# A change to a kernel

A Trainium2 kernel in raw Bass. Each change is traced through the code before it is run; then its result is given, and at the end why.

## The inputs

From the reference program:

~~~python
D_MODEL = 1024
BATCH = 1
SEQ = 256
DEPTH = 2
N_A_LAYERS = DEPTH // 2
N_B_LAYERS = DEPTH - N_A_LAYERS
Q_BLOCK = 128
NEG_INF = -1e30
NORM_EPS = 1e-6
NSA_HEADS = 16
NSA_GROUPS = 4
NSA_HPG = NSA_HEADS // NSA_GROUPS
NSA_DH = 64
CMP_BLOCK = 32
CMP_STRIDE = 16
CMP_HIDDEN = 256
SLC_BLOCK = 64
SLC_TOP = 16
WINDOW = 512
FORCE_SCORE = 1e4
NSA_IN_WIDTH = NSA_HEADS * NSA_DH + 6 * NSA_GROUPS * NSA_DH + 3 * NSA_HEADS
MLA_HEADS = 8
QK_NOPE = 128
QK_ROPE = 64
MLA_V = 128
Q_LORA = 384
KV_LORA = 256
ROPE_THETA = 10000.0
FFN_HIDDEN = -(-8 * D_MODEL // (3 * 256)) * 256
_gather_bg = jax.vmap(jax.vmap(lambda src, idx: src[idx]))
N_MIXERS = 2
D_FF = 2816
CONV_WIDTH = 31
N_HEADS = 8
HEAD_DIM = 64
QK_WIDTH = N_HEADS * 2 * HEAD_DIM
V_WIDTH = N_HEADS * 2 * HEAD_DIM
RMS_EPS = 1e-6
SUBLN_EPS = 1e-5
LN_EPS = 1e-5
N_CONV_LAYERS = (DEPTH + 1) // 2
N_ATTN_LAYERS = DEPTH // 2
_drawn_inputs = setup_inputs
def setup_inputs(seed=0):
    out = dict(first_inputs(seed))
    for name, value in second_inputs(seed + 1).items():
        if name != "x":
            out[name + "_2"] = value
    return out
def setup_inputs(seed=0):
    import zlib
    import numpy as np
    out = dict(_drawn_inputs(seed))
    spreads = {}
    factors = {'a_attn_norm': 3.271,
     'a_q_norm': 7.081,
     'a_kcmp_norm': 8.0,
     'a_kslc_norm': 8.0,
     'a_kwin_norm': 8.0,
     'a_cmp_pos_k': 8.0,
     'a_cmp_pos_v': 4.598,
     'a_cmp_k_b1': 8.0,
     'a_cmp_v_b1': 8.0,
     'kv_norm': 7.716,
     'kv_c_norm': 7.987,
     'kv_k_norm': 8.0,
     'b_attn_norm': 8.0,
     'b_q_a_norm': 8.0,
     'b_q_norm': 8.0,
     'conv_b_pw1_2': 21.299,
     'conv_ln_b_2': 22.686,
     'attn_lambda_q1_2': 30.94,
     'attn_subln_g_2': 21.968,
     'ffn_norm_pre_2': 6.706,
     'ffn_norm_post_2': 8.0,
     'mix_norm_pre_2': 4.996,
     'mix_norm_post_2': 6.871,
     'conv_b_dw_2': 8.0,
     'conv_ln_g_2': 8.0,
     'conv_b_pw2_2': 8.0,
     'attn_lambda_q2_2': 8.0,
     'attn_lambda_k2_2': 8.0}
    for name, (base, spread) in spreads.items():
        noise = np.random.default_rng([zlib.crc32(name.encode()), seed]).standard_normal(out[name].shape)
        drawn = base * np.exp(spread * noise) if base else spread * noise
        out[name] = jnp.asarray(drawn.astype(out[name].dtype))
    for name, factor in factors.items():
        out[name] = (out[name] * factor).astype(out[name].dtype)
    return out
~~~

## The kernel

This version passes the check below. Parts that the changes do not touch are left out, as marked.

~~~python
from contextlib import ExitStack
import numpy as np
import concourse.bass as bass
from concourse import mybir
ALU = mybir.AluOpType
ACT = mybir.ActivationFunctionType
F32 = mybir.dt.float32
F32R = mybir.dt.float32r
AX = mybir.AxisListType.X
P = 128
T = 256
NT = T // P
D = 1024
# ... lines 14 to 17 left out
H1, G1, DH = 16, 4, 64
CMP_BLOCK, CMP_STRIDE, CMP_HIDDEN = 32, 16, 256
NCMP = (T - CMP_BLOCK) // CMP_STRIDE + 1
GJ = G1 * NCMP
IN_W = H1 * DH + 6 * G1 * DH + 3 * H1
COL_KC, COL_VC, COL_KS, COL_VS, COL_KW, COL_VW, COL_G = (H1 * DH + i * G1 * DH for i in range(7))
H2, NOPE, ROPE, VD = 8, 128, 64, 128
QL, KVL = 384, 256
# ... lines 26 to 31 stand in the diff
GROUP = P // STACK
SHIFTS = -(-TAPS // STACK)
# ... lines 34 to 40 left out
U_IN, U_CMP, U_OUT, U_F1 = 0, 7, 10, 13
U_KVA, U_QA, U_KVB, U_QB, U_MO, U_F2 = 35, 36, 37, 39, 41, 44
U_F3, U_PW1, U_PW2, U_F4, U_F5 = 66, 88, 94, 97, 119
U_QKV, U_WO, U_F6, U_END = 141, 149, 152, 174
# ... lines 45 to 51 stand in the diff
for _n, _w in COLS:
    CO[_n] = _at
    _at += _w
NCOLS = _at
RO = {"kpe": 0, "qpe": 64, "lambda": 128}
# ... lines 57 to 63 stand in the diff
NORM = 62
NKEEP = KO["biasc"]
SLOPES1 = [float(np.float32(2.0) ** np.float32(-8.0 * (h + 1) / H1)) for h in range(H1)]
# ... lines 67 to 82 left out
def projection_plan():
    plan, last, flip, eva, evd = {}, {}, 0, 0, 0
    for u in sorted(STEPS):
# ... lines 86 to 91 left out
        before = max([last.get(b, -1) for row in banks for b in row])
# ... lines 93 to 95 left out
        plan[u] = (banks, before, eva, evd)
        for row in banks:
# ... lines 98 to 104 stand in the diff
RD, _at = {}, 0
for _n, _w in ROUNDS:
    RD[_n] = _at
# ... lines 108 to 121 left out
        _at += _w
FUNITS = [U_F1, U_F2, U_F3, U_F4, U_F5, U_F6]
# ... lines 124 to 129 stand in the diff
    if kind == "mla":
        return [(0, 0), (1, 0), (1, 1)]
    return [(0, 0), (0, 1)]
def build(nc, stream, cols_d, rows_d, wide_d, taps_d, x_d, const_d, out_d):
    ctx = ExitStack()
    with ctx:
        def sb(name, shape, dt=F32):
            return ctx.enter_context(nc.sbuf_tensor(name, shape, dt))
# ... lines 138 to 143 left out
        xn = sb("xn", [P, NT, D])
        hthi = sb("hthi", [P, DC, T], F32R)
        htlo = sb("htlo", [P, DC, T], F32R)
        proj = sb("proj", [P, 7168])
        tr = sb("tr", [P, 8192])
        att = sb("att", [P, 3072])
# ... lines 150 to 152 left out
        cols = sb("cols", [P, NCOLS])
# ... lines 154 to 156 left out
        ss = sb("ss", [P, 64])
        std = sb("std", [P, 64])
        rs = sb("rs", [P, 64])
# ... lines 160 to 166 stand in the diff
        lam = sb("lam", [P, 8])
        lamt = sb("lamt", [P, 128])
        sgain = sb("sgain", [P, 1])
        rb = sb("rb", [P, T])
        extra = sb("extra", [P, STACK * UPITCH])
        bank = [ctx.enter_context(nc.psum_tensor(f"bank{i}", [P, 512], F32)) for i in range(8)]
        acc, tp, gub = bank[0:4], bank[4:6], bank[6:8]
        ident = const[:, KO["ident"]:KO["ident"] + P]
# ... lines 175 to 177 left out
        biasc = wide[:, :, :].rearrange("p a n -> p (a n)")[:, 0:NCONST - NKEEP]
        p1 = proj[:, 0:NT * IN_W].rearrange("p (t n) -> p t n", t=NT)
# ... lines 180 to 194 left out
        diff_o = proj[:, 0:NT * D].rearrange("p (t n) -> p t n", t=NT)
        qT = tr[:, 0:2048].rearrange("p (c n) -> p c n", c=8)
        kz = tr[:, 2048:6144].rearrange("p (m g n) -> p m g n", m=2, g=8)
# ... lines 198 to 209 stand in the diff
        kT2 = tr[:, 2048:4096].rearrange("p (c n) -> p c n", c=8)
        qpe = att[:, 0:1024].rearrange("p (t h n) -> p t h n", t=NT, h=H2)
        qpT = tr[:, 4096:5120].rearrange("p (c n) -> p c n", c=4)
# ... lines 213 to 241 left out
        s_tr = sem("transposed")
        s_tf = [sem("transpose_bank_taken_0"), sem("transpose_bank_taken_1")]
# ... lines 244 to 254 left out
        s_tap, s_gtd = sem("tap_weights_loaded"), sem("gated_stored")
        s_stk = [sem(f"stacked_{i}") for i in range(SLOTS)]
# ... lines 257 to 263 stand in the diff
            "conv_std", "lny_ready", "conv_hi", "conv_lo",
            "lam_sum", "lam_exp", "sub_ready")}
        plan = projection_plan()
        block = ctx.enter_context(nc.Block())
        def pw1_ready(eng, u, m, c):
            if m == 0:
                eng.wait_ge(s_pw, sum(1 for w in PW1 for mm, q in enumerate(w) if mm == 0 and q % 2 and q <= 2 * c + 1))
# ... lines 271 to 275 left out
        def _(sp):
# ... lines 277 to 279 left out
            sp.dma_start(cols[:, :], cols_d).then_inc(s_ldc, 16)
# ... lines 281 to 285 left out
            sp.dma_start(biasc, const_d[:, NKEEP:NCONST]).then_inc(s_ldbc, 16)
# ... lines 287 to 338 left out
        def _(act):
            n = dict(own=0, thi=0)
            def own(ins):
                n["own"] += 1
                ins.then_inc(s_act, 1)
                act.wait_ge(s_act, n["own"])
            def hi_a(u, i=0):
                s = u % 2
                act.wait_ge(s_lda[s], i * 16 + 16 * (u // 2 + 1))
                if u >= 2:
                    act.wait_ge(s_usea, i * 2 + (u - 1))
                nc.scalar.activation(whi[:, s, 0:UA], raw[:, s, 0:UA], ACT.Copy).then_inc(s_hia, 1)
            def hi_b(u, i=0):
# ... lines 352 to 355 left out
                nc.scalar.activation(whi[:, s, UA:UNIT], raw[:, s, UA:UNIT], ACT.Copy).then_inc(s_hib, 1)
            def step(u, dst=None, m=None, first=False):
# ... lines 358 to 361 left out
                if dst is not None:
# ... lines 363 to 366 left out
                    for j, (c, w) in enumerate(STEPS[u][2]):
                        ins = nc.scalar.activation(dst(0, u, c, w), acc[banks[0][j]][:, 0:w], ACT.Copy,
                                                   scale=1.0 if m is None else rs[:, NORM:NORM + 1])
# ... lines 370 to 377 left out
            def sqrt_table():
                nc.scalar.activation(lam[:, 6:7], ident[:, 0:1], ACT.Sqrt)
# ... lines 380 to 386 stand in the diff
                for t in range(NT):
                    if m == 0:
# ... lines 389 to 394 left out
            def operand(name, chunks, free, after_first=None, out=hthi):
                if free:
                    act.wait_ge(s_useb, free)
                for a in range(0, len(chunks), 2):
# ... lines 399 to 401 left out
                    act.wait_ge(s_tr, r + 1)
                    for j, (dst, gain) in enumerate(chunks[a:a + 2]):
                        ins = nc.scalar.activation(out[:, dst, :], tp[r % 2][:, j * T:(j + 1) * T], ACT.Copy,
                                                   scale=1.0 if gain is None else gain)
# ... lines 406 to 432 left out
            def mixer_out(first):
                for w in range(3):
# ... lines 435 to 442 left out
                    for t in range(NT):
                        at = 8 + 3 * t + w
                        ins = nc.scalar.activation(junk[2 * w + t][:, 0:STEPS[u][2][0][1]], m_out[:, t, sl], ACT.Square,
                                                   accum_out=ss[:, at:at + 1])
                    ins.then_inc(s_eva, 1)
# ... lines 448 to 454 stand in the diff
                    if kind == "nsa" and i % 4 == 3:
                        act.wait_ge(s_pv, g + 1)
                        nc.scalar.activation(hthi[:, i // 4, :], gub[(i // 4) % 2][:, 0:T], ACT.Copy).then_inc(s_oh, 1)
                    if kind == "mla":
                        act.wait_ge(s_pv, g + 1)
                        nc.scalar.activation(hthi[:, i, :], gub[i % 2][:, 0:T], ACT.Copy).then_inc(s_oh, 1)
                    if kind == "diff":
                        act.wait_ge(s_pv, g + 1)
                        first = pw[:, g % 2, 4 * (g // 2 % 2):4 * (g // 2 % 2) + 1]
                        nc.scalar.activation(diff_o[:, i % 2, (i // 2) * P:(i // 2 + 1) * P], gub[g % 2][:, 0:P], ACT.Copy,
                                             scale=first)
                        at = (i % 2) * H3 + i // 2
                        nc.scalar.activation(xflat[:, i * P:(i + 1) * P], gub[g % 2][:, 0:P], ACT.Square, scale=first,
                                             accum_out=ss[:, at:at + 1])\
                            .then_inc(s_od, 1)
                        if i == cnt - 2:
                            sqrt_table()
                for i in range(cnt + LAG):
                    if i >= LAG:
                        post(i - LAG)
# ... lines 475 to 481 stand in the diff
                                                       scale=1.0 if kind == "nsa" else -1.0,
                                                       bias=nmax[:, g % 2, b:b + 1],
# ... lines 484 to 495 stand in the diff
            operand("op_attn", [(c, col("attn_norm", c)) for c in range(DC)], 0)
            for u in range(U_IN, U_IN + 7):
                step(u, lambda t, u, c, w: p1[:, t, (u - U_IN) * PITCH + c:(u - U_IN) * PITCH + c + w], 0, u == U_IN)
                if u == U_IN + 4:
                    r = RD["kcvc"] + 1
                    act.wait_ge(s_tr, r + 1)
# ... lines 502 to 505 left out
                    ins.then_inc(s_tf[r % 2], 1)
# ... lines 507 to 519 left out
            for v in range(2):
                act.wait_ge(s_usea, U_CMP + 2 + v)
                act.wait_ge(ev["ss1_ready"], 1)
                ins = nc.scalar.activation(hx[:, v * T:(v + 1) * T], acc[2 + v][0:GJ, 0:CMP_HIDDEN], ACT.Copy)
            ins.then_inc(ev["hx_ready"], 1)
            sqrt("qk1", 48, DH, EPS)
            r = RD["hx"]
            act.wait_ge(s_tr, r + 1)
# ... lines 528 to 530 left out
            ins.then_inc(s_tf[r % 2], 1)
            act.wait_ge(ev["gelu_in"], 1)
            nc.scalar.activation(att[:, 480:720], att[:, 240:480], ACT.Sigmoid, scale=2 * 0.7978845608028654)\
# ... lines 534 to 543 stand in the diff
                ins = nc.scalar.activation(kcz[m * 64:(m + 1) * 64, m, :], tp[r % 2][m * 64:(m + 1) * 64, 0:GJ], ACT.Copy,
# ... lines 545 to 576 stand in the diff
            operand("op_f1", [(c, col("ffn_norm", c)) for c in range(DC)], U_F1)
# ... lines 578 to 642 left out
            for r in range(4):
                rr = RD["k2"] + r
                act.wait_ge(s_tr, rr + 1)
                nc.scalar.activation(kT2[:, 2 * r:2 * r + 2, :], tp[rr % 2][:, :].rearrange("p (a n) -> p a n", a=2),
                                     ACT.Copy, scale=col("knope")).then_inc(s_tf[rr % 2], 1)
            for r in range(2):
                rr = RD["kpe"] + r
                act.wait_ge(s_tr, rr + 1)
                nc.scalar.activation(kpT[:, 2 * r:2 * r + 2, :], tp[rr % 2][:, :].rearrange("p (a n) -> p a n", a=2),
                                     ACT.Copy).then_inc(s_tf[rr % 2], 1)
# ... lines 653 to 737 left out
        def _(pe):
# ... lines 739 to 742 left out
            def bank_free(r):
                if r >= 2:
                    pe.wait_ge(s_tf[r % 2], r // 2)
# ... lines 746 to 748 left out
            def rounds(name, cnt, per, blocks, first=0, spare=0):
                for q in range(cnt):
                    r = RD[name] + first + q
                    bank_free(r)
                    for j, (rows_out, width, src) in enumerate(blocks(q)):
                        ins = nc.tensor.transpose(tp[r % 2][0:rows_out, j * per:j * per + width], src,
                                                  const[0:width, KO["ident"]:KO["ident"] + width])
                    ins.then_inc(s_tr, 1)
                    busy(spare)
# ... lines 758 to 788 left out
            def taken(name, cnt):
                last = RD[name] + cnt - 1
                for r in (last - 1, last):
                    pe.wait_ge(s_tf[r % 2], r // 2 + 1)
# ... lines 793 to 852 left out
            def gate_up(f, c, i=0, halfway=None):
                s, b = (f + c) % 2, c % 2
                pe.wait_ge(s_loa, i * 2 + (f + c + 1))
                for half in range(2):
                    for k in range(DC):
                        if halfway is not None and half == 0 and k == DC // 2:
                            halfway()
                        at = half * 1024 + k * P
# ... lines 861 to 890 left out
            def down_prev(f, fi, i):
# ... lines 892 to 894 left out
                for t in range(NT):
                    for j in range(2):
                        lhs, sl = slice(t * P, (t + 1) * P), slice(UA + j * 512, UA + (j + 1) * 512)
                        for a, w in ((hidhi, whi), (hidhi, wlo), (hidlo, whi)):
# ... lines 899 to 905 stand in the diff
                    if g >= 4:
# ... lines 907 to 922 left out
                    else:
                        h, t = i // 2, i % 2
                        for m in range(2):
                            ins = nc.tensor.matmul(b[:, m * T:(m + 1) * T], qT[:, h, t * P:(t + 1) * P], kz[:, m, h, :],
# ... lines 927 to 933 stand in the diff
                        ins = nc.tensor.transpose(tp[r % 2][:, j * P:(j + 1) * P], s_pr[:, g % 2, br, k * P:(k + 1) * P],
# ... lines 935 to 941 stand in the diff
                        return s_pt[:, g % 2, j * P:(j + 1) * P]
                    if kind == "nsa":
                        h, t = i // 2, i % 2
# ... lines 945 to 951 stand in the diff
                    elif kind == "mla":
# ... lines 953 to 957 left out
                    else:
# ... lines 959 to 961 left out
                        for k in range(NT):
                            ins = nc.tensor.matmul(gub[g % 2][:, 0:P], pt(k), p3[:, k, 2048 + h * P:2048 + (h + 1) * P],
                                                   start=k == 0, stop=k == NT - 1)
# ... lines 965 to 975 stand in the diff
            step(U_IN, ready=x_operand("op_attn", 0))
# ... lines 977 to 986 left out
            for w in range(3):
                u = U_CMP + w
                s = u % 2
                for m in range(12 if w < 2 else 8):
# ... lines 991 to 999 left out
                    at = slice(m * CMP_HIDDEN, (m + 1) * CMP_HIDDEN)
# ... lines 1001 to 1006 left out
                if w < 2:
# ... lines 1008 to 1041 stand in the diff
            ffn(0, 1)
            step(U_KVA, ready=x_operand("op_kv", 2))
# ... lines 1044 to 1156 left out
        def _(dve):
            n = dict(own=0)
            V = nc.vector
            def own(ins):
                n["own"] += 1
                ins.then_inc(s_dve, 1)
                dve.wait_ge(s_dve, n["own"])
            def lo_a(u, i=0):
                s = u % 2
                dve.wait_ge(s_hia, i * 2 + (u + 1))
                V.tensor_tensor(wlo[:, s, 0:UA], raw[:, s, 0:UA], whi[:, s, 0:UA].bitcast(F32), ALU.subtract)\
                    .then_inc(s_loa, 1)
# ... lines 1169 to 1204 left out
            def rstd(name, cnt, r=P, at=0):
                dve.wait_ge(s_std, RSTD[name] + 1)
                V.reciprocal(rs[0:r, at:at + cnt], std[0:r, at:at + cnt]).then_inc(s_rs, 1)
                dve.wait_ge(s_rs, RSTD[name] + 1)
# ... lines 1209 to 1228 left out
            def ffn(fi, m):
                f = FUNITS[fi]
                def chunk(j, i=0, first=False):
# ... lines 1232 to 1241 left out
                    V.tensor_tensor(hidf[:, j, :], sg[:, j, :], gu[:, j, T:2 * T], ALU.mult).then_inc(s_hf, 1)
# ... lines 1243 to 1253 left out
            def add_ffn(f):
                for j in range(2):
                    for t in range(NT):
# ... lines 1257 to 1261 left out
                        V.tensor_tensor(x[:, t, sl], x[:, t, sl], acc[2 * t + j][:, :], ALU.add).then_inc(s_x, 1)
            def post_ffn(k, row):
                done = 4 * [0, None, 1, 2, None, 3][k]
                def gained(n_):
                    t, j = n_ % 2, n_ // 2
                    sl = slice(j * 512, (j + 1) * 512)
                    V.scalar_tensor_tensor(out=xn[:, t, sl], in0=acc[2 * t + j][:, :], scalar=0.5, in1=wide[:, row % 2, sl],
                                           op0=ALU.mult, op1=ALU.mult).then_inc(s_fg, 1)
# ... lines 1270 to 1274 left out
                V.tensor_tensor(ss[:, 0:2], ss[:, 8:12].rearrange("p (t j) -> p t j", j=2)[:, :, 0],
                                ss[:, 8:12].rearrange("p (t j) -> p t j", j=2)[:, :, 1], ALU.add).then_inc(s_phs, 1)
# ... lines 1277 to 1282 left out
                for j in range(2):
                    for t in range(NT):
                        add_scaled(t, slice(j * 512, (j + 1) * 512)).then_inc(s_x, 1)
# ... lines 1286 to 1294 left out
            def add_second_half(k):
                dve.wait_ge(s_fg, POST_BASE[k] + POST_PIECES[k])
                for t in range(NT):
                    add_scaled(t, slice(512, 1024)).then_inc(s_x, 1)
            def mixer_out(first, k, row, bias=None):
# ... lines 1300 to 1321 left out
                    gained(w)
                dve.wait_ge(s_eva, plan[first + 2][2])
# ... lines 1324 to 1330 stand in the diff
                    dve.wait_ge(s_sco, g + 1)
                    if g >= 2:
# ... lines 1333 to 1336 left out
                    if kind == "mla":
                        mask = const[:, KO["mask"]:KO["mask"] + 512].rearrange("p (t n) -> p t n", t=2)
                        for b in range(2):
                            at, nk = 16 + 8 * b + i, P * (b + 1)
# ... lines 1341 to 1356 left out
                def probs(i):
# ... lines 1358 to 1361 left out
                    at = 4 * (g // 2 % 2) if kind == "diff" else 0
# ... lines 1363 to 1388 left out
                for i in range(cnt + LAG):
                    if i < cnt:
# ... lines 1391 to 1396 stand in the diff
            dve.wait_ge(s_ldc, 16)
            operand("op_attn", [(c, col("attn_norm", c)) for c in range(DC)])
            def blocks():
                dve.wait_ge(s_tf[(RD["kcvc"] + 1) % 2], (RD["kcvc"] + 1) // 2 + 1)
                for v in range(2):
                    for half in range(2):
                        src = kc2[:, v, :, :, :].rearrange("p a b n -> p (a b) n").rearrange("p g (j c r) -> p g j c r", c=8, r=2)
                        src = src[:, :, half:half + NCMP, :, 0].rearrange("p g j c -> p c g j")
                        at = (v * 16 + half * 8) * GJ
                        pos = cols[:, CO["pos"] + v * 16 + half * 8:CO["pos"] + v * 16 + half * 8 + 8]
# ... lines 1407 to 1409 left out
            for u in range(U_IN, U_IN + 7):
                step(u, lambda t, u, c, w: p1[:, t, (u - U_IN) * PITCH + c:(u - U_IN) * PITCH + c + w], 0, u == U_IN,
                     blocks if u == U_IN + 5 else None)
                if u == U_IN + 4:
                    r = RD["kcvc"]
                    dve.wait_ge(s_tr, r + 1)
# ... lines 1416 to 1419 left out
                    ins.then_inc(s_tf[r % 2], 1)
                    dve.wait_ge(s_tf[r % 2], r // 2 + 1)
            for v in range(2):
                h = slice(v * 16 * GJ, (v + 1) * 16 * GJ)
                own(V.tensor_copy(blkhi[:, h], blk[:, h]))
                V.tensor_tensor(blklo[:, h], blk[:, h], blkhi[:, h].bitcast(F32), ALU.subtract).then_inc(ev["blk_ready"], 1)
# ... lines 1426 to 1432 left out
            V.tensor_reduce(ss[:, 0:48], att[:, 0:3072].rearrange("p (a n) -> p a n", n=DH), AX, ALU.add)\
                .then_inc(ev["ss1_ready"], 1)
# ... lines 1435 to 1456 stand in the diff
                    src = p1[:, t, c:c + 256].rearrange("p (g n) -> p g n", g=G1)
                    r = rs[:, 24 * t + 16 + 4 * b:24 * t + 20 + 4 * b].unsqueeze(2).to_broadcast([P, G1, DH])
# ... lines 1459 to 1483 stand in the diff
                pv = pr_cmp[t].rearrange("p (h n) -> p h n", h=H1)
                dve.wait_ge(ev[f"ce{t}"], 1)
                own(V.tensor_reduce(cst[:, 1, :], pv, AX, ALU.add))
                own(V.reciprocal(cst[:, 2, :], cst[:, 1, :]))
                own(V.scalar_tensor_tensor(out=cst[:, 3, :], in0=cst[:, 2, :],
# ... lines 1489 to 1497 stand in the diff
            add_ffn(U_F1)
# ... lines 1499 to 1519 left out
            cos, sin = (const[:, KO[n_]:KO[n_] + ROPE].rearrange("p (t n) -> p t n", t=NT) for n_ in ("cos", "sin"))
# ... lines 1521 to 1581 left out
            for r in range(4):
                rr = RD["q2"] + r
                dve.wait_ge(s_tr, rr + 1)
                V.tensor_scalar(qT[:, 2 * r:2 * r + 2, :], tp[rr % 2][:, :].rearrange("p (a n) -> p a n", a=2),
                                col("qnope"), None, ALU.mult).then_inc(s_tf[rr % 2], 1)
            for r in range(2):
                rr = RD["qpe"] + r
                dve.wait_ge(s_tr, rr + 1)
                V.tensor_copy(qpT[:, 2 * r:2 * r + 2, :], tp[rr % 2][:, :].rearrange("p (a n) -> p a n", a=2))\
                    .then_inc(s_tf[rr % 2], 1)
# ... lines 1592 to 1648 left out
            V.tensor_reduce(lam[:, 0:2], lamt[:, :].rearrange("p (a n) -> p a n", a=2), AX, ALU.add).then_inc(ev["lam_sum"], 1)
            def q3_copies(first):
                for r in (first, first + 1):
                    rr = RD["q3"] + r
                    dve.wait_ge(s_tr, rr + 1)
# ... lines 1654 to 1656 left out
                    ins.then_inc(s_tf[rr % 2], 1)
# ... lines 1658 to 1724 left out
def lay_cols(a):
# ... lines 1726 to 1729 left out
    parts = {
        "attn_norm": v(a["a_attn_norm"]), "kv_norm": v(a["kv_norm"]), "b_attn_norm": v(a["b_attn_norm"]),
# ... lines 1732 to 1737 stand in the diff
        "kv_c_norm": v(a["kv_c_norm"]), "q_a_norm": v(a["b_q_a_norm"]),
        "knope": a["kv_k_norm"][:NOPE, None], "qnope": a["b_q_norm"][0, :NOPE, None],
# ... lines 1740 to 1742 left out
    return np.ascontiguousarray(np.concatenate([parts[n] for n, _ in COLS], 1))
# ... lines 1744 to 1756 left out
def shape_constants():
    f = np.float32
    tok, key = np.arange(T), np.arange(T)
    allowed = key[None, :] <= tok[:, None]
    dist = (key[None, :] - tok[:, None]).astype(f)
    def tiles(m):
# ... lines 1763 to 1772 stand in the diff
        "ident": np.eye(P, dtype=f), "ones": np.full((P, P), f(1.0 / D)),
        "causal": tiles(np.where(allowed, dist, f(-1e32))), "mask": tiles(np.where(allowed, f(0), f(-1e30))),
        "dist": tiles(np.abs(dist)), "biasc": tiles(biasc.reshape(T, -1)),
        "valid": tiles((tok >= CMP_BLOCK - 1).astype(f)[:, None]), "cos": tiles(np.cos(ang)), "sin": tiles(np.sin(ang)),
# ... lines 1777 to 1796 left out
~~~

## The check

Each version is built for the chip and then run in the instruction-level simulator with its race detector on. The run must end, and the outputs must be finite and agree with the reference within bounds. A version can fail by a data race, a semaphore race, a deadlock, NaN or inf, wrong values, a read of memory that it has not written, or a refusal by the build. The simulator fills memory that was never written with NaN and refuses most reads of bytes that still belong to an earlier tile.

## Change 1, to the kernel above

~~~diff
--- before.py
+++ after.py
@@ -26,6 +26,7 @@
 QK = NOPE + ROPE
 FF = 2816
 FC = FF // P
+HPG = H1 // G1
 TAPS = 31
 PAD = (TAPS - 1) // 2
 STACK = 4
@@ -45,7 +46,7 @@
 UNITS = U_END + 2
 COLS = [("attn_norm", 8), ("kv_norm", 8), ("b_attn_norm", 8), ("ffn_norm", 16), ("ffn_pre", 32),
         ("mix_pre", 16), ("q_norm", 1), ("kcmp_norm", 1), ("kslc_norm", 1), ("kwin_norm", 1),
-        ("b1", 4), ("pos", 32), ("w2", 256), ("kv_c_norm", 2), ("q_a_norm", 3), ("knope", 1),
+        ("b1", 4), ("pick", HPG), ("pos", 32), ("w2", 256), ("kv_c_norm", 2), ("q_a_norm", 3), ("knope", 1),
         ("qnope", 1), ("b_pw1", 16), ("ln_g", 8), ("ln_b", 8), ("b_dw", 8),
         ("subln", 1)]
 CO, _at = {}, 0
@@ -57,7 +58,7 @@
 NROWS = 128 + 4 * 64
 KO, _at = {}, 0
 for _n, _w in (("ident", 128), ("ones", 128), ("causal", 512), ("mask", 512), ("dist", 512),
-               ("valid", 2), ("cos", 64), ("sin", 64), ("biasc", 2 * H1 * GJ)):
+               ("valid", 2), ("cos", 64), ("sin", 64), ("biasc", 2 * H1 * NCMP)):
     KO[_n] = _at
     _at += _w
 NCONST = _at
@@ -98,7 +99,7 @@
             for b in row:
                 last[b] = u
     return plan
-ROUNDS = [("op_attn", 4), ("kcvc", 2), ("hx", 1), ("q1", 4), ("kcmp", 1), ("k1", 4), ("pc0", 4), ("pc1", 4), ("nsa", 2 * H1),
+ROUNDS = [("op_attn", 4), ("kcvc", 2), ("hx", 1), ("q1", 4), ("kcmp", 1), ("k1", 2), ("pc0", 1), ("pc1", 1), ("nsa", 2 * H1 + 2),
           ("op_f1", 4), ("r_f1", 1), ("op_kv", 4), ("op_bq", 4), ("op_ckv", 1), ("op_qa", 2), ("k2", 4),
           ("kpe", 2), ("q2", 4), ("qpe", 2), ("mla", H2), ("op_f2", 4), ("r_f2", 1), ("op_f3", 4), ("r_f3", 1), ("op_conv", 4), ("r_conv", 1), ("op_f4", 4), ("r_f4", 1),
           ("op_f5", 4), ("r_f5", 1), ("op_qkv", 4), ("q3", 4), ("k3", 4), ("diff", 2 * H3), ("op_wo", 4), ("op_f6", 4), ("r_f6", 1)]
@@ -124,6 +125,12 @@
 POST_PIECES = [4, 3, 4, 4, 3, 4]
 POST_BASE = [sum(POST_PIECES[:k]) for k in range(6)]
 AFTER_POST = (5, 6, 7, 8, 9)
+K1_GROUPS = [(0, 1), (4, 5), (2, 3), (6, 7)]
+K1_ITEM = 4
+def k1_round(r):
+    return RD["k1"] + r if r < 2 else RD["nsa"] + K1_ITEM + r - 2
+def item_round(kind, i):
+    return RD[kind] + i + (2 if kind == "nsa" and i >= K1_ITEM else 0)
 def item_blocks(kind, i):
     if kind == "nsa":
         return [(b, k) for b in range(2) for k in range(i % 2 + 1)]
@@ -160,7 +167,6 @@
         nmax = sb("nmax", [P, 2, 16])
         lsum = sb("lsum", [P, 2, 16])
         pw = sb("pw", [P, 2, 16])
-        vcmp = sb("vcmp", [GJ, DH])
         kcd = sb("kcd", [GJ, 2, DH])
         kcz = sb("kcz", [P, 2, GJ])
         cst = sb("cst", [P, 4, H1])
@@ -198,12 +204,14 @@
         sq1 = att[:, 0:NT * 24 * 64].rearrange("p (t n) -> p t n", t=NT)
         blk = tr[:, 6144:6144 + 1920]
         kd = tr[:, 6144:8192].rearrange("p (t g d n) -> p t g d n", t=NT, g=8, d=2)
-        pct = [xn[0:GJ, :, :].rearrange("p t n -> p (t n)").rearrange("p (h n) -> p h n", h=H1),
-               tr[0:GJ, 6144:8192].rearrange("p (h n) -> p h n", h=H1)]
+        pct = [xn[0:GJ, 0, t * 512:(t + 1) * 512].rearrange("p (g n) -> p g n", g=G1) for t in range(NT)]
+        hid_k = att[:, 720:840].rearrange("p (a n) -> p a n", a=2)
+        hid_v = att[:, 1536:2016].rearrange("p (a g n) -> p a g n", a=2, g=G1)
+        vz = xn[0:GJ, 1, :].rearrange("p (g h n) -> p g h n", g=G1, h=HPG)
         kc2 = xn[:, :, :].rearrange("p t n -> p (t n)").rearrange("p (v a b n) -> p v a b n", v=2, a=2, b=2)
         hx = att[0:GJ, 1024:1536]
-        sc_cmp = [att[:, 0:H1 * GJ], proj[:, NT * IN_W:NT * IN_W + H1 * GJ]]
-        pr_cmp = [att[:, 1024:1024 + H1 * GJ], att[:, 2048:2048 + H1 * GJ]]
+        sc_cmp = [att[:, 0:H1 * NCMP], proj[:, NT * IN_W:NT * IN_W + H1 * NCMP]]
+        pr_cmp = [att[:, 1024:1024 + H1 * NCMP], att[:, 2048:2048 + H1 * NCMP]]
         xflat = xn[:, :, :].rearrange("p t n -> p (t n)")
         blkhi = hthi[:, :, :].rearrange("p c n -> p (c n)")[:, 0:1920]
         blklo = htlo[:, :, :].rearrange("p c n -> p (c n)")[:, 0:1920]
@@ -257,7 +265,7 @@
         s_dw, s_cc = sem("chunk_convolved"), sem("chunk_biased")
         ev = {name: sem(name) for name in (
             "blk_ready", "sq1_ready", "ss1_ready", "qn_ready", "kd_ready",
-            "hx_ready", "gelu_in", "gelu_sig", "gelu_ready", "w2_done", "kcd_ready",
+            "hx_ready", "vz_ready", "gelu_in", "gelu_sig", "gelu_ready", "w2_done", "kcd_ready",
             "gates_ready", "cs0", "cs1", "cm0", "cm1", "ce0", "ce1", "cp0", "cp1", "kz_zeroed",
             "ckv_ready", "qa_ready", "k2_sq", "k2_ss", "q2_sq", "q2_ss", "k2n_ready", "q2n_ready", "kpe_ready",
             "qpe_ready", "mean_done", "centred", "sq_ready", "var_done",
@@ -380,7 +388,7 @@
             def sqrt(name, cnt, dim, eps, at=0):
                 if RSTD[name] >= 1:
                     act.wait_ge(s_rs, RSTD[name])
-                r = vcmp.shape[0] if name == "kcmp" else P
+                r = GJ if name == "kcmp" else P
                 nc.scalar.activation(std[0:r, at:at + cnt], ss[0:r, at:at + cnt], ACT.Sqrt,
                                      scale=1.0 / dim, bias=eps).then_inc(s_std, 1)
             def norm(m):
@@ -448,7 +456,7 @@
             def post_mixer(k):
                 act.wait_ge(s_phs, k + 1)
                 sqrt(f"post{k}", 2, D, EPS)
-            def attention(kind):
+            def attention(kind, besides={}):
                 base, cnt = ITEM0[kind], NITEM[kind]
                 def post(i):
                     g = base + i
@@ -475,7 +483,7 @@
                     g = base + i
                     if i < cnt:
                         act.wait_ge(s_bia, g + 1)
-                        act.wait_ge(s_tr, RD[kind] + max(i - 1, 0))
+                        act.wait_ge(s_tr, item_round(kind, i - 2) + 1 if i >= 2 else RD[kind])
                         for b in range(2):
                             nk = {"nsa": P * (i % 2 + 1), "mla": P * (b + 1), "diff": T}[kind]
                             ins = nc.scalar.activation(s_pr[:, g % 2, b, 0:nk], s_sc[:, g % 2, b, 0:nk], ACT.Exp,
@@ -484,12 +492,14 @@
                                                        accum_out=lsum[:, g % 2, b:b + 1])
                         ins.then_inc(s_exp, 1)
                     if 1 <= i <= cnt:
-                        g, r = base + i - 1, RD[kind] + i - 1
+                        g, r = base + i - 1, item_round(kind, i - 1)
                         w = P * len(item_blocks(kind, i - 1))
                         act.wait_ge(s_tr, r + 1)
                         if g >= 2:
                             act.wait_ge(s_pv, g - 1)
                         nc.scalar.activation(s_pt[:, g % 2, 0:w], tp[r % 2][:, 0:w], ACT.Copy).then_inc(s_tf[r % 2], 1)
+                    if i in besides:
+                        besides[i]()
             hi_a(0)
             act.wait_ge(s_ldc, 16)
             act.wait_ge(s_ldi, 16)
@@ -534,10 +544,13 @@
                 .then_inc(ev["gelu_sig"], 1)
             nc.scalar.activation(gates[:, :, :], p1[:, :, COL_G:COL_G + 48], ACT.Sigmoid).then_inc(ev["gates_ready"], 1)
             sqrt_table()
-            hi_a(U_CMP + 3)
             act.wait_ge(ev["w2_done"], 1)
             own(nc.scalar.activation(att[0:GJ, 960:1024], gub[0][0:GJ, 0:DH], ACT.Square, accum_out=ss[0:GJ, 0:1]))
             sqrt("kcmp", 1, DH, EPS)
+            for h in range(HPG):
+                ins = nc.scalar.activation(vz[:, :, h, :], gub[0][0:GJ, DH:DH + G1 * DH].rearrange("p (g n) -> p g n", g=G1),
+                                           ACT.Copy, scale=cols[0:GJ, CO["pick"] + h:CO["pick"] + h + 1])
+            ins.then_inc(ev["vz_ready"], 1)
             r = RD["kcmp"]
             act.wait_ge(s_tr, r + 1)
             for m in range(2):
@@ -545,32 +558,31 @@
                                            scale=cols[m * 64:(m + 1) * 64, CO["kcmp_norm"]:CO["kcmp_norm"] + 1])
             ins.then_inc(s_tf[r % 2], 1)
             def k1_copy(r):
-                rr = RD["k1"] + r
+                rr = k1_round(r)
                 act.wait_ge(s_tr, rr + 1)
                 if r == 0:
                     act.wait_ge(ev["kz_zeroed"], 1)
-                g0 = 2 * r
-                name = "kslc_norm" if r < 2 else "kwin_norm"
+                g0 = K1_GROUPS[r][0]
+                name = "kslc_norm" if g0 < G1 else "kwin_norm"
                 for m in range(2):
                     ins = nc.scalar.activation(
                         kz[m * 64:(m + 1) * 64, m, g0:g0 + 2, :],
                         tp[rr % 2][m * 64:(m + 1) * 64, :].rearrange("p (a n) -> p a n", a=2), ACT.Copy,
                         scale=cols[m * 64:(m + 1) * 64, CO[name]:CO[name] + 1])
                 ins.then_inc(s_tf[rr % 2], 1)
-            k1_copy(0)
             for t in range(NT):
+                k1_copy(t)
                 act.wait_ge(ev[f"cm{t}"], 1)
                 nc.scalar.activation(pr_cmp[t], sc_cmp[t], ACT.Exp).then_inc(ev[f"ce{t}"], 1)
-                k1_copy(t + 1)
-            k1_copy(3)
             for t in range(NT):
-                for q in range(4):
-                    r = RD[f"pc{t}"] + q
-                    act.wait_ge(s_tr, r + 1)
-                    nc.scalar.activation(pct[t][:, 4 * q:4 * q + 4, :],
-                                         tp[r % 2][0:GJ, :].rearrange("p (h n) -> p h n", h=4), ACT.Copy)\
-                        .then_inc(s_tf[r % 2], 1)
-            attention("nsa")
+                r = RD[f"pc{t}"]
+                act.wait_ge(s_tr, r + 1)
+                nc.scalar.activation(pct[t], tp[r % 2][0:GJ, :].rearrange("p (g n) -> p g n", g=G1), ACT.Copy)\
+                    .then_inc(s_tf[r % 2], 1)
+            def more_keys():
+                k1_copy(2)
+                k1_copy(3)
+            attention("nsa", {K1_ITEM: more_keys, 8: lambda: hi_a(U_OUT)})
             for u in range(U_OUT, U_OUT + 3):
                 step(u)
             hi_a(U_F1 + 1)
@@ -899,7 +911,7 @@
                             ins = nc.tensor.matmul(acc[2 * t + j][:, :], a[:, 1, lhs], w[:, s, sl], start=False, stop=False,
                                                    skip_group_check=True)
                 ins.then_inc(s_useb, 1)
-            def attention(kind):
+            def attention(kind, entry=None, besides={}):
                 base, cnt = ITEM0[kind], NITEM[kind]
                 def scores(i):
                     g = base + i
@@ -927,7 +939,7 @@
                                                    start=True, stop=True)
                     ins.then_inc(s_sco, 1)
                 def transposes(i):
-                    g, r = base + i, RD[kind] + i
+                    g, r = base + i, item_round(kind, i)
                     pe.wait_ge(s_prob, g + 1)
                     bank_free(r)
                     for j, (br, k) in enumerate(item_blocks(kind, i)):
@@ -935,7 +947,7 @@
                                                   ident)
                     ins.then_inc(s_tr, 1)
                 def values(i):
-                    g, r = base + i, RD[kind] + i
+                    g, r = base + i, item_round(kind, i)
                     pe.wait_ge(s_tf[r % 2], r // 2 + 1)
                     blocks = item_blocks(kind, i)
                     def pt(j):
@@ -945,7 +957,9 @@
                         if i % 4 == 0 and i >= 8:
                             pe.wait_ge(s_ol, i // 4 - 1)
                         out = gub[(h // 2) % 2][(h % 2) * 64:(h % 2 + 1) * 64, t * P:(t + 1) * P]
-                        nc.tensor.matmul(out, vcmp[:, :], pct[t][:, h, :], start=True, stop=False)
+                        if i == 0:
+                            pe.wait_ge(ev["vz_ready"], 1)
+                        nc.tensor.matmul(out, vz[:, h // HPG, h % HPG, :], pct[t][:, h // HPG, :], start=True, stop=False)
                         for j, (br, k) in enumerate(blocks):
                             c = (COL_VS, COL_VW)[br] + (h // 4) * DH
                             ins = nc.tensor.matmul(out, p1[:, k, c:c + DH], pt(j), start=False, stop=j == len(blocks) - 1)
@@ -965,11 +979,15 @@
                     ins.then_inc(s_pv, 1)
                 scores(0)
                 scores(1)
+                if entry is not None:
+                    entry()
                 for i in range(cnt + 2):
                     if i + 2 < cnt:
                         scores(i + 2)
                     if 1 <= i <= cnt:
                         transposes(i - 1)
+                    if i in besides:
+                        besides[i]()
                     if i >= 2:
                         values(i - 2)
             pe.wait_ge(s_ldi, 16)
@@ -1008,34 +1026,48 @@
                     ins.then_inc(s_useb, 1)
             pe.wait_ge(ev["hx_ready"], 1)
             rounds("hx", 1, GJ, lambda q: [(P, GJ, hx[:, j * P:(j + 1) * P]) for j in range(4)])
+            def q1_rounds(first):
+                rounds("q1", 2, P, lambda q: [(P, P, p1[:, t, c * P:(c + 1) * P])
+                                              for c in (2 * (first + q), 2 * (first + q) + 1) for t in range(NT)], first)
             pe.wait_ge(ev["qn_ready"], 1)
-            rounds("q1", 4, P, lambda q: [(P, P, p1[:, t, c * P:(c + 1) * P]) for c in (2 * q, 2 * q + 1) for t in range(NT)])
+            q1_rounds(0)
             pe.wait_ge(ev["gelu_ready"], 1)
-            for v in range(2):
+            w2 = cols[:, CO["w2"]:CO["w2"] + 4 * DH].rearrange("p (a n) -> p a n", a=4)
+            for half in range(2):
+                nc.tensor.matmul(gub[0][0:GJ, 0:DH], hid_k[:, half, :], w2[:, half, :], start=half == 0, stop=half == 1)
+            for g in range(G1):
                 for half in range(2):
-                    ins = nc.tensor.matmul(gub[0][0:GJ, v * DH:(v + 1) * DH], att[:, 720 + (2 * v + half) * GJ:720 + (2 * v + half + 1) * GJ],
-                                           cols[:, CO["w2"] + (2 * v + half) * DH:CO["w2"] + (2 * v + half + 1) * DH],
+                    ins = nc.tensor.matmul(gub[0][0:GJ, (1 + g) * DH:(2 + g) * DH], hid_v[:, half, g, :], w2[:, 2 + half, :],
                                            start=half == 0, stop=half == 1)
             ins.then_inc(ev["w2_done"], 1)
+            q1_rounds(2)
             pe.wait_ge(ev["kcd_ready"], 1)
             rounds("kcmp", 1, P, lambda q: [(P, GJ, kcd[:, :, :].rearrange("p d n -> p (d n)"))])
             taken("kcmp", 1)
             pe.wait_ge(ev["kz_zeroed"], 1)
             for t in range(NT):
                 for c in range(H1 // 2):
-                    at = (c % 4) * 2 * GJ
-                    ins = nc.tensor.matmul(acc[2 - 2 * t + c // 4][:, at:at + 2 * GJ], qT[:, c, t * P:(t + 1) * P],
-                                           kcz[:, :, :].rearrange("p m n -> p (m n)"), start=True, stop=True)
+                    own_group = slice(c // 2 * NCMP, (c // 2 + 1) * NCMP)
+                    ins = nc.tensor.matmul(acc[2 + t][:, 2 * c * NCMP:2 * (c + 1) * NCMP], qT[:, c, t * P:(t + 1) * P],
+                                           kcz[:, :, own_group], start=True, stop=True)
                 ins.then_inc(ev[f"cs{t}"], 1)
+            def keys(r):
+                bank_free(r)
+                for j, (g, t) in enumerate((g, t) for g in K1_GROUPS[next(q for q in range(4) if k1_round(q) == r)] for t in range(NT)):
+                    ins = nc.tensor.transpose(tp[r % 2][:, j * P:(j + 1) * P], kd[:, t, g, :, :].rearrange("p d n -> p (d n)"), ident)
+                ins.then_inc(s_tr, 1)
+            def compressed():
+                for t in range(NT):
+                    pe.wait_ge(ev[f"cp{t}"], 1)
+                    rounds(f"pc{t}", 1, P, lambda q: [(GJ, P, pr_cmp[t][:, g * GJ:(g + 1) * GJ]) for g in range(G1)])
+            def more_keys():
+                keys(k1_round(2))
+                keys(k1_round(3))
             pe.wait_ge(ev["kd_ready"], 1)
-            rounds("k1", 4, P, lambda q: [(P, P, kd[:, t, g, :, :].rearrange("p d n -> p (d n)"))
-                                          for g in (2 * q, 2 * q + 1) for t in range(NT)])
-            for t in range(NT):
-                pe.wait_ge(ev[f"cp{t}"], 1)
-                rounds(f"pc{t}", 4, P, lambda q: [(GJ, P, pr_cmp[t][:, (4 * q + j) * GJ:(4 * q + j + 1) * GJ])
-                                                  for j in range(4)])
-            taken("pc1", 4)
-            attention("nsa")
+            keys(k1_round(0))
+            keys(k1_round(1))
+            taken("k1", 2)
+            attention("nsa", entry=compressed, besides={K1_ITEM: more_keys})
             pe.wait_ge(s_ol, 8)
             for u in range(U_OUT, U_OUT + 3):
                 step(u)
@@ -1324,7 +1356,7 @@
                 V.tensor_reduce(ss[:, 0:2], ss[:, 8:14].rearrange("p (t j) -> p t j", t=NT), AX, ALU.add).then_inc(s_phs, 1)
                 rstd(f"post{k}", 2)
                 add_first_half(k)
-            def attention(kind):
+            def attention(kind, besides={}):
                 base, cnt = ITEM0[kind], NITEM[kind]
                 def bias(i):
                     g, t = base + i, i % 2
@@ -1391,6 +1423,8 @@
                         bias(i)
                     if 1 <= i <= cnt:
                         probs(i - 1)
+                    if i in besides:
+                        besides[i]()
                     if i >= LAG:
                         post(i - LAG)
             lo_a(0)
@@ -1435,22 +1469,31 @@
             dve.wait_ge(ev["ss1_ready"], 1)
             rstd("qk1", 48)
             dve.wait_ge(ev["blk_ready"], 2)
-            for t in range(NT):
+            def q_scaled(t):
                 qv = p1[:, t, 0:1024].rearrange("p (h n) -> p h n", h=H1)
-                ins = V.tensor_tensor(qv, qv, rs[:, 24 * t:24 * t + 16].unsqueeze(2).to_broadcast([P, H1, DH]), ALU.mult)
-            ins.then_inc(ev["qn_ready"], 1)
+                return V.tensor_tensor(qv, qv, rs[:, 24 * t:24 * t + 16].unsqueeze(2).to_broadcast([P, H1, DH]), ALU.mult)
+            q_scaled(0)
             r = RD["hx"]
             dve.wait_ge(s_tf[r % 2], r // 2 + 1)
             own(V.tensor_tensor(att[:, 240:480], att[:, 0:240], att[:, 0:240], ALU.mult))
             own(V.tensor_scalar(att[:, 240:480], att[:, 240:480], 0.044715, 1.0, ALU.mult, ALU.add))
             V.tensor_tensor(att[:, 240:480], att[:, 240:480], att[:, 0:240], ALU.mult).then_inc(ev["gelu_in"], 1)
+            q_scaled(1).then_inc(ev["qn_ready"], 1)
+            dve.wait_ge(ev["gelu_sig"], 1)
+            V.tensor_tensor(att[:, 720:840], att[:, 480:600], att[:, 0:120], ALU.mult)
+            V.tensor_tensor(hid_v.rearrange("p a g (h n) -> p (a g) h n", h=HPG),
+                            att[:, 600:720].rearrange("p (a n) -> p a n", n=NCMP).unsqueeze(2).to_broadcast([P, 2 * G1, HPG, NCMP]),
+                            att[:, 120:240].rearrange("p (a n) -> p a n", n=NCMP).unsqueeze(2).to_broadcast([P, 2 * G1, HPG, NCMP]),
+                            ALU.mult).then_inc(ev["gelu_ready"], 1)
             for r in range(4):
                 rr = RD["q1"] + r
                 dve.wait_ge(s_tr, rr + 1)
                 V.tensor_scalar(qT[:, 2 * r:2 * r + 2, :], tp[rr % 2][:, :].rearrange("p (a n) -> p a n", a=2),
                                 col("q_norm"), DH ** -0.5, ALU.mult, ALU.mult).then_inc(s_tf[rr % 2], 1)
-            dve.wait_ge(ev["gelu_sig"], 1)
-            V.tensor_tensor(att[:, 720:960], att[:, 480:720], att[:, 0:240], ALU.mult).then_inc(ev["gelu_ready"], 1)
+            rstd("kcmp", 1, GJ)
+            for d in range(2):
+                ins = V.tensor_scalar(kcd[:, d, :], gub[0][0:GJ, 0:DH], rs[0:GJ, 0:1], None, ALU.mult)
+            ins.then_inc(ev["kcd_ready"], 1)
             for t in range(NT):
                 for b in range(2):
                     c = (COL_KS, COL_KW)[b]
@@ -1459,25 +1502,16 @@
                     for d in range(2):
                         ins = V.tensor_tensor(kd[:, t, 4 * b:4 * b + 4, d, :], src, r, ALU.mult)
             ins.then_inc(ev["kd_ready"], 1)
-            rstd("kcmp", 1, GJ)
-            V.tensor_copy(vcmp[:, :], gub[0][0:GJ, DH:2 * DH])
-            for d in range(2):
-                ins = V.tensor_scalar(kcd[:, d, :], gub[0][0:GJ, 0:DH], rs[0:GJ, 0:1], None, ALU.mult)
-            ins.then_inc(ev["kcd_ready"], 1)
-            lo_a(U_CMP + 3)
             dve.wait_ge(ev["gates_ready"], 1)
             dve.wait_ge(s_ldbc, 16)
             dve.wait_ge(s_ldk, 16)
             for t in range(NT):
                 dve.wait_ge(ev[f"cs{t}"], 1)
-                for b in range(2):
-                    w = 8 * GJ
-                    k = (2 * t + b) * w
-                    ins = V.tensor_tensor(sc_cmp[t][:, b * w:(b + 1) * w], biasc[:, k:k + w], acc[2 - 2 * t + b][:, 0:w], ALU.add)
-                own(ins)
+                w = H1 * NCMP
+                own(V.tensor_tensor(sc_cmp[t], biasc[:, t * w:(t + 1) * w], acc[2 + t][:, 0:w], ALU.add))
                 sv = sc_cmp[t].rearrange("p (h n) -> p h n", h=H1)
                 own(V.tensor_reduce(cst[:, 0, :], sv, AX, ALU.max))
-                V.tensor_tensor(sv, sv, cst[:, 0, :].unsqueeze(2).to_broadcast([P, H1, GJ]), ALU.subtract)\
+                V.tensor_tensor(sv, sv, cst[:, 0, :].unsqueeze(2).to_broadcast([P, H1, NCMP]), ALU.subtract)\
                     .then_inc(ev[f"cm{t}"], 1)
                 dve.wait_ge(ev[f"cm{t}"], 1)
             for t in range(NT):
@@ -1489,9 +1523,9 @@
                                            scalar=const[:, KO["valid"] + t:KO["valid"] + t + 1],
                                            in1=gates[:, t, :].rearrange("p (h n) -> p h n", n=3)[:, :, 0],
                                            op0=ALU.mult, op1=ALU.mult))
-                V.tensor_tensor(pv, pv, cst[:, 3, :].unsqueeze(2).to_broadcast([P, H1, GJ]), ALU.mult)\
+                V.tensor_tensor(pv, pv, cst[:, 3, :].unsqueeze(2).to_broadcast([P, H1, NCMP]), ALU.mult)\
                     .then_inc(ev[f"cp{t}"], 1)
-            attention("nsa")
+            attention("nsa", {10: lambda: lo_a(U_OUT)})
             add_steps(U_OUT)
             operand("op_f1", [(c, col("ffn_norm", c)) for c in range(DC)])
             ffn(0, 1)
@@ -1732,6 +1766,7 @@
         "ffn_norm": v(a["ffn_norm"]), "ffn_pre": v(a["ffn_norm_pre_2"]), "mix_pre": v(a["mix_norm_pre_2"]),
         "q_norm": twice(a["a_q_norm"][0]), "kcmp_norm": twice(a["a_kcmp_norm"][0]),
         "kslc_norm": twice(a["a_kslc_norm"][0]), "kwin_norm": twice(a["a_kwin_norm"][0]),
+        "pick": np.pad(np.repeat(np.eye(HPG, dtype=np.float32), NCMP, 0), ((0, P - GJ), (0, 0))),
         "b1": np.concatenate([v(a["a_cmp_k_b1"]), v(a["a_cmp_v_b1"])], 1),
         "pos": np.concatenate([v(a["a_cmp_pos_k"]), v(a["a_cmp_pos_v"])], 1),
         "w2": np.concatenate([chunks(a["a_cmp_k_w2"][0]).reshape(P, -1), chunks(a["a_cmp_v_w2"][0]).reshape(P, -1)], 1),
@@ -1763,10 +1798,10 @@
         return m.reshape(NT, P, -1).transpose(1, 0, 2).reshape(P, -1).astype(f)
     j = np.arange(NCMP)
     end, mid = j * CMP_STRIDE + CMP_BLOCK - 1, (j * CMP_STRIDE).astype(f) + f(0.5 * (CMP_BLOCK - 1))
-    biasc = np.full((T, H1, G1, NCMP), f(-1e30))
+    biasc = np.full((T, H1, NCMP), f(-1e30))
     for h in range(H1):
         b = -f(SLOPES1[h]) * (tok.astype(f)[:, None] - mid[None, :])
-        biasc[:, h, h // (H1 // G1)] = np.where(end[None, :] <= tok[:, None], b, f(-1e30))
+        biasc[:, h] = np.where(end[None, :] <= tok[:, None], b, f(-1e30))
     inv = f(10000.0) ** (-np.arange(0, ROPE, 2, dtype=f) / f(ROPE))
     ang = tok.astype(f)[:, None] * inv[None, :]
     parts = {
~~~

### Trace

1. Hunks in order.
 - HPG = 4; a "pick" column group of width 4. biasc shrinks to 2·16·15 = 480 columns.
 - ROUNDS: k1 2, pc0 and pc1 1 each, nsa 34. New K1_GROUPS, k1_round and item_round.
 - vcmp is removed. pct, hid_k, hid_v, vz, sc_cmp and pr_cmp are new views of xn, att and proj. vz_ready is added.
 - ACT: vz from gub[0]; k1 copies reordered; one copy per pc round; hi_a(U_OUT) moved into attention.
 - PE: q1 split in two, ten w2 matmuls, scores into acc[2+t], keys split, `entry` and `besides`.
 - DVE: q scaling split, kcd ahead of kd, narrower softmax, lo_a(U_OUT) moved.
 - Host: pick and biasc.

2. Constants. NCMP = 15 and GJ = 60, so H1·NCMP = 240. `np.repeat(np.eye(HPG), NCMP, 0)` is 60×4, padded to 128×4, matching ("pick", 4). Row h·15+n has its one in column h.

3. Views of att. Gelu uses 0:240, 240:480 and 480:720; hid_k is 720:840; the Square junk is 960:1024; hx is 1024:1536; hid_v is 1536:2016 (2·4·60 = 480). pr_cmp is 1024:1264 and 2048:2288. pr_cmp[0] covers part of hx, but ACT's Exp waits on cm0, behind cs0 and the PE's earlier hx transposes. hid_v covers old sq1 bytes, whose reduction DVE awaited with `dve.wait_ge(ev["ss1_ready"], 1)`. No live bytes are lost.

4. Views of xn. pct takes row t=0, 2·512 columns; vz takes row t=1, 4·4·64 = 1024. kc2 covered all of xn. Its DVE reads produced blk, hence blk_ready, the U_CMP products, hx and w2_done before ACT writes vz. kd at tr[6144:8192] formerly gave way to pct[1]; no printed line writes there now before the later keys are transposed.

5. Values arithmetic. The (half, group) rows of 15 are broadcast by `.unsqueeze(2).to_broadcast([P, 2 * G1, HPG, NCMP])`, so each group gives 60 stationary columns (h n). `gub[0][0:GJ, (1 + g) * DH:(2 + g) * DH]` ends at column 320 of 512. vz keeps only head h's 15 rows by pick. pct holds the group's 60 probabilities in the same (h n) order. The product is therefore head h's compressed output. The five accumulation groups in gub[0] run one after another over disjoint columns, so clearing written-bits spoils no partial sum.

6. Compressed scores. For c, heads 2c and 2c+1 belong to group c//2, and `kcz[:, :, own_group]` is [P,2,15], written to 30 columns at 2c·15. c = 0 gives 0:30, c = 4 gives 120:150, c = 7 gives 210:240. Sixteen heads of 15 match biasc[:, h]. The output is flat while the moving operand has two free dims; the counts agree at 30, and no stated hardware rule forbids it. Rows before token 31 hold only masked scores, their sum is finite and `valid` zeroes them.

7. Rounds: q1 7–10, kcmp 11, k1 12–13, pc 14–15, nsa 16–49. `taken("k1", 2)` waits for 7 on both transpose semaphores: bank 0 has rounds 0..12 and bank 1 has 1..13, seven each. Items 0–3 use 16–19, later keys 20–21, item 4 uses 22, item 31 uses 49. values(0) waits s_tf[0] ≥ 9, which includes pc0's round 14; values(1) waits s_tf[1] ≥ 9, which includes round 15.

8. Can scores read unfinished keys? Groups 0,1 and 4,5 serve heads 0–7, items 0–15, and are taken before scores(0). scores(16) is issued at PE loop 14. Item 4's `bank_free(22)` and item 5's `bank_free(23)` already waited for the copies of 20 and 21.

9. Can loop 4 lock up? Round 21 needs item 3's round 19 copied. ACT makes that copy in its loop 4 before `besides[i]()`. Its s_pv wait is 2, met by values(0) and values(1) at PE loops 2 and 3, and exp(4) needs scores(4), issued at PE loop 2. The cycle does not form. The exp wait at i=6 is round 22+1, item 4's transposes, so s_pr is free.

10. Weight move. ACT performs hi_a(10) in loop 8; DVE lo_a(10) in loop 10 waits for it after issuing bias(10) and probs(9). ACT loop 8 needs only earlier DVE work. SP's load loop is left out.

11. Reordered DVE work. PE's first two q1 rounds need older copies only; gelu_ready precedes DVE's q1 copies, and PE's last two q1 rounds follow the w2 products. rstd("kcmp") overwrites rs column 0, head 0 at t=0, already used by q_scaled(0); kd reads 16–23 and 40–47. kcd before kd loses no wait.

12. acc banks. cs0 and cs1 overwrite acc[2] and acc[3], read by ACT before hx_ready. The early scores(0) and scores(1) run before `compressed()`. Their bank choice is left out, so nothing is claimed from it. scores(2) follows the cp0 and cp1 waits.

13. gub[0] is read by two engines. ACT runs sqrt("kcmp"), then four vz reads of columns 64:320; DVE, after rstd("kcmp"), reads columns 0:64 for kcd. Does anything order them? DVE does not wait on vz_ready, and ACT waits for the kcmp round only after vz. They are unordered. The Trainium skill's PSUM page says two engines' reads of one bank and quadrant collide on the chip, with error 1004 and wrong data, disjoint columns included. This is a real hazard on silicon.

14. How does that pair meet the check? Neither access writes, and the columns are disjoint, so there is no byte conflict. DVE must first finish all four q1 copies, the last two behind PE rounds issued after the w2 products; meanwhile ACT needs only Square, sqrt and four copies after w2_done. That delay makes overlap less likely but orders nothing. PE's later write is held by `pe.wait_ge(ev["vz_ready"], 1)` and by kcd_ready.

15. Weighing. Arithmetic, rounds and waits close on the printed lines. The riskiest new access is vz's read of gub[0]: its ordering against the later PE write closes, but its ordering against DVE's read does not. The forecast is a narrow pass, with a bank conflict there as the chief alternative.

Verdict before the run: it passes the check (chance of passing: 59 in 100).

### Result

The version failed with a data race.

~~~text
PsumBankConflict: PSUM bank conflict (core 0): DVE READ(bank6) and the earlier Activation READ(bank6) both use PSUM bank 6, partitions 0-31, and nothing orders them: the earlier instruction is Activation instruction #62 and engine DVE is only synchronized with Activation instructions through #58.
Prior Instruction I-344 : ACT Activation out=[dt.float32@xn_set+1216:[[2048, 60], [256, 4], [1, 64]]] in=[dt.float32@bank6_set+64:[[512, 60], [1, 256]], 0, dt.float32@cols_set+99:[[436, 60], [1, 1]], 0] func=ActivationFunctionType.Copy  update:S[vz_ready]++1
Current Instruction I-7428 : DVE TensorScalarPtr wait:S[rstd_done]>=3 out=[dt.float32@kcd_set:[[128, 60], [1, 64]]] in=[dt.float32@bank6_set:[[512, 60], [1, 64]], dt.float32@rs_set:[[64, 60], [1, 1]]] op0=AluOpType.mult reverse0=False op1=AluOpType.bypass reverse1=False apply_transpose=False is_tensor_scalar_addr=False is_scalar_tensor_tensor=False is_tensor_tensor_scan=False negate_second_output=False 
~~~

## Trying a fix

Step 13 found this: I-344 is ACT #62, a `vz` copy from columns 64:320 of bank 6, `gub[0]`; I-7428 is DVE's `kcd` read of columns 0:64, ordered only through ACT #58. Before that read DVE must wait for `vz_ready`.

~~~diff
--- before.py
+++ after.py
@@ -1492,4 +1492,5 @@
                                 col("q_norm"), DH ** -0.5, ALU.mult, ALU.mult).then_inc(s_tf[rr % 2], 1)
             rstd("kcmp", 1, GJ)
+            dve.wait_ge(ev["vz_ready"], 1)
             for d in range(2):
                 ins = V.tensor_scalar(kcd[:, d, :], gub[0][0:GJ, 0:DH], rs[0:GJ, 0:1], None, ALU.mult)
~~~

The last of the four `vz` copies raises `vz_ready`, so DVE's two `kcd` reads follow all of ACT's reads of `gub[0]`. ACT needs nothing later from DVE for those copies: they follow `sqrt("kcmp")`, already awaited by `rstd`, so no cycle forms. The count stays 1, and PE's wait is unaffected. What remains is a fault hidden behind this one, chiefly in the left-out score banks or the buffers that now overlap later keys. Chance of passing: 82 in 100.

The patched version passed the check.

The pass confirms the order that the new wait supplies; the patched version was not run on a chip. The patch cures the fault and orders no more than the bank rule asks. It gives up the overlap of the `kcd` reads with the `vz` copies. "DVE must wait for `vz_ready`" is too strong: issuing `sqrt("kcmp", 1, DH, EPS)` after the `vz` loop would order them too. The forecast's remaining risk guessed at left-out lines.

## Why change 1 failed

The rule is on the Trainium skill's PSUM page: two engines on one bank and quadrant at the same time collide, reads against reads and disjoint columns included. Before the change, DVE made the later reads of the w2 products in that bank, for `vcmp` and `kcd`, and ACT's only read of them, the Square, came before the sqrt that DVE awaits. Where the reads overlap on a chip, the page gives error 1004 and mostly wrong data.

The trace in hindsight. Step 13 found the exact pair and said "They are unordered." Step 14 then discounted it: "Neither access writes, and the columns are disjoint, so there is no byte conflict." That treats the race detector as comparing bytes and needing a write, while the rule already stated in step 13 goes by bank and quadrant.

Step 14 also weighed the delay from the q1 copies. It admitted that this orders nothing, and an ordering check does not need an actual overlap. Step 15 inherited the error and made the conflict only "the chief alternative".

`rstd("kcmp", 1, GJ)`, which waits on a sqrt issued before the `vz` loop, was enough, with the bank rule of step 13, to settle a failure. The patched version passed with nothing but one wait added after that line.

To carry over. When a change makes two engines access one PSUM bank in the same quadrant, by reads or writes, look for an order through semaphores between the two accesses, direct or by way of other engines; disjoint columns, two reads or a likely time gap do not replace it.
